# A change to a kernel

A Trainium2 kernel in raw Bass. Each change is traced through the code before it is run; then its result is given, and at the end why.

## The inputs

From the reference program:

~~~python
D_MODEL = 1024
BATCH = 1
SEQ = 1024
DEPTH = 1
DEC_BATCH = 8
DEC_SEQ = 4
PAST_LEN = 4096
PAGE_SIZE = 128
HEAD_DIM = 64
ATT_WIDTH = D_MODEL // 2
ATT_HEADS = ATT_WIDTH // HEAD_DIM
ATT_BRANCHES = ((128, 1), (512, 4), (2048, 16))
ATT_WINDOW = max(w for w, _ in ATT_BRANCHES)
ATT_SCALE = HEAD_DIM ** -0.5
HGRN_WIDTH = D_MODEL // 2
HGRN_DK = 128
HGRN_DV = 128
HGRN_HEADS = HGRN_WIDTH // HGRN_DK
HGRN_CHUNK = 64
MIX_WIDTH = ATT_WIDTH + HGRN_WIDTH
IN_SPLITS = (ATT_WIDTH, ATT_WIDTH, ATT_WIDTH, HGRN_WIDTH, HGRN_WIDTH, HGRN_WIDTH, HGRN_WIDTH)
IN_COLS = sum(IN_SPLITS)
N_KEYS = 128
N_EXPERTS = N_KEYS * N_KEYS
PEER_HEADS = 8
PEER_DKEY = 256
PEER_TOPK = 16
PEER_BLOCK = 128
EPS = 1e-6
kernel_name = "hybrid_dilated_attn_hgrn2_peer_step"
_drawn_inputs = setup_inputs
def setup_inputs(seed: int = 0) -> dict:
    key = jax.random.key(seed)
    ks = jax.random.split(key, 20)
    f32 = jnp.float32
    win_buf = min(ATT_WINDOW, PAST_LEN)
    nrm = lambda k, shape, s: jax.random.normal(k, shape, f32) * s
    return {
        "x_prompt": nrm(ks[0], (BATCH, SEQ, D_MODEL), 1.0),
        "x_sample": nrm(ks[1], (DEC_BATCH, DEC_SEQ, D_MODEL), 1.0),
        "cache_k_win": nrm(ks[2], (DEPTH, DEC_BATCH, win_buf, ATT_HEADS, HEAD_DIM), 1.0),
        "cache_v_win": nrm(ks[3], (DEPTH, DEC_BATCH, win_buf, ATT_HEADS, HEAD_DIM), 1.0),
        "state_hgrn": nrm(ks[4], (DEPTH, DEC_BATCH, HGRN_HEADS, HGRN_DK, HGRN_DV), 0.5),
        "norm1_w": 1.0 + nrm(ks[5], (DEPTH, D_MODEL), 0.02),
        "w_in": nrm(ks[6], (DEPTH, D_MODEL, IN_COLS), D_MODEL ** -0.5),
        "hgrn_norm_w": 1.0 + nrm(ks[7], (DEPTH, HGRN_DV), 0.02),
        "hgrn_lb_logits": nrm(ks[8], (DEPTH + 1, HGRN_WIDTH), 0.1),
        "w_out": nrm(ks[9], (DEPTH, MIX_WIDTH, D_MODEL), MIX_WIDTH ** -0.5),
        "norm2_w": 1.0 + nrm(ks[10], (DEPTH, D_MODEL), 0.02),
        "peer_wq": nrm(ks[11], (DEPTH, D_MODEL, PEER_HEADS * PEER_DKEY), D_MODEL ** -0.5),
        "peer_sub_keys": nrm(ks[12], (DEPTH, PEER_HEADS, 2, N_KEYS, PEER_DKEY // 2), (PEER_DKEY // 2) ** -0.5),
        "peer_u": nrm(ks[13], (DEPTH, N_EXPERTS, D_MODEL), D_MODEL ** -0.5),
        "peer_v": nrm(ks[14], (DEPTH, N_EXPERTS, D_MODEL), 0.5),
        "norm_f_w": 1.0 + nrm(ks[15], (D_MODEL,), 0.02),
    }
def setup_inputs(seed=0):
    import zlib
    import numpy as np
    out = dict(_drawn_inputs(seed))
    spreads = {}
    factors = {}
    for name, (base, spread) in spreads.items():
        noise = np.random.default_rng([zlib.crc32(name.encode()), seed]).standard_normal(out[name].shape)
        drawn = base * np.exp(spread * noise) if base else spread * noise
        out[name] = __import__('jax').numpy.asarray(drawn.astype(out[name].dtype))
    for name, factor in factors.items():
        out[name] = (out[name] * factor).astype(out[name].dtype)
    return out
~~~

## The kernel

This version passes the check below. Parts that the changes do not touch are left out, as marked.

~~~python
from contextlib import ExitStack
import concourse.bass as bass
from concourse import mybir
F32 = mybir.dt.float32
F16 = mybir.dt.float16
I32 = mybir.dt.int32
U32 = mybir.dt.uint32
ALU = mybir.AluOpType
ACT = mybir.ActivationFunctionType
AX = mybir.AxisListType
P = 128
D = 1024
DC = D // P
SEQ = 1024
SB, ST = 8, 4
NS = SB * ST
T = SEQ + NS
TT = SEQ // P
SL = 352
NSL = T // SL
H, DH = 8, 64
G, DK = 4, 128
NB = 2048
EPS = 1e-6
EXPERTS = 16384
PH, PK, TOPK = 8, 128, 16
# ... lines 27 to 30 left out
NCOL = NKEY + NS
CH = 32
NCH = SEQ // CH
FQ, FK, FHQ, FHF, FHG = range(5)
# ... lines 35 to 53 left out
W_SCALE = 16.0
# ... lines 55 to 67 left out
def shift_window(sp, x, n, windows_shifted):
    name, b, quarter = ("k", "v")[n % 2], n // 8, n // 2 % 4
# ... lines 70 to 73 left out
class Rows:
    def __init__(self, nc, c, m, x, half, name):
        sem = lambda n: c.enter_context(nc.semaphore(f"{name}_{n}"))
        self.half, self.table = half, x["experts"]
        self.slots, self.sums, self.row = m["row_slots"], m["row_sums"], m["x_row"]
        self.index, self.weight = m["row_index"], m["row_weight"]
        self.dots, self.acts, self.scaled = m["row_dots"], m["row_acts"], m["row_scaled"]
# ... lines 81 to 89 left out
    def dot(self, dve, k):
# ... lines 91 to 96 left out
        dve.tensor_tensor_reduce(self.slots[:, s, 0:D], self.slots[:, s, 0:D], self.row, 1.0, 0.0,
                                 ALU.mult, ALU.add, self.dots[:, s:s + 1]).then_inc(self.dot_ready, 1)
    def scale(self, act, k):
# ... lines 100 to 105 left out
        act.activation(self.scaled[:, s:s + 1], self.acts[:, s:s + 1], ACT.Copy,
                       scale=self.weight[:, self.half, k:k + 1]).then_inc(self.scale_ready, 1)
    def add(self, dve, k):
# ... lines 109 to 113 left out
        dve.scalar_tensor_tensor(out=total, in0=self.slots[:, s, D:2 * D], scalar=self.scaled[:, s:s + 1], in1=total,
                                 op0=ALU.mult, op1=ALU.add).then_inc(self.row_added, 1)
def flat(ap):
    return ap.rearrange("p a b -> p (a b)")
def build(nc, x):
    with ExitStack() as whole:
        arena = whole.enter_context(nc.sbuf_tensor("arena", [P, WORDS], F32))
        psum = whole.enter_context(nc.psum_tensor("psum", [P, 8, 512], F32))
        consts = whole.enter_context(nc.sbuf_tensor("consts", [P, 288], F32))
        def at(word, *shape):
            n = 1
            for s in shape:
                n *= s
            v = arena[:, word:word + n]
            if len(shape) == 2:
                v = v.rearrange("p (a b) -> p a b", a=shape[0])
            if len(shape) == 3:
                v = v.rearrange("p (a b c) -> p a b c", a=shape[0], b=shape[1])
            return v
# ... lines 133 to 159 left out
def project_in(nc, x, m, kv_out, windows_shifted, bias_loaded):
    psum, xn, feat, at = m["psum"], m["xn"], m["feat"], m["at"]
    parts = xn.bitcast(F16).rearrange("p c (k t) -> p c k t", k=2)
    with ExitStack() as c:
        sem = lambda n: nc.alloc_semaphore(name=n)
        word = W0
# ... lines 166 to 181 left out
        squared = sem("squared")
# ... lines 183 to 194 left out
        def _(sp):
# ... lines 196 to 205 left out
            sp.dma_start(m["bias"], x["bias_prompt"]).then_inc(bias_loaded, 16)
# ... lines 207 to 212 left out
        def _(pool):
            pool.memset(m["ones"], 1.0).then_inc(consts_ready, 1)
            pool.memset(m["ident"], 0.0).then_inc(consts_ready, 1)
# ... lines 216 to 219 left out
            pool.memset(m["eps"], EPS).then_inc(consts_ready, 1)
# ... lines 221 to 224 left out
        def _(act):
            for q in range(DC):
# ... lines 227 to 229 left out
                act.activation(sq[:, q % 2, :], xn[:, q, :], ACT.Square).then_inc(squared, 1)
# ... lines 231 to 235 left out
            for s in range(NSL):
                last = act.activation(rstd[:, s * SL:(s + 1) * SL], psum[:, s, 0:SL], ACT.Sqrt,
                                      bias=m["eps"], scale=1.0 / D)
# ... lines 239 to 250 left out
        def _(pe):
            pe.wait_ge(consts_ready, 6)
            for q in range(DC):
                pe.wait_ge(squared, q + 1)
# ... lines 255 to 293 left out
        def _(dve):
# ... lines 295 to 322 left out
            with dve.Fori(0, 5) as i:
                for p in range(2):
                    for j in range(2):
                        dve.wait_ge(group_ready, i * 4 + 2 * p + j + 1)
                        dve.sem_inc(settled["dve"], 1)
                        for s in range(NSL):
                            last = dve.tensor_scalar(
                                m["arena"][:, bass.ds(F0 + i * (4 * T) + (2 * p + j) * T + s * SL, SL)],
                                psum[:, 3 * j + s, 0:SL], kscale[:, bass.ds(i, 1)], None, ALU.mult)
# ... lines 332 to 334 left out
            for i in range(2):
                for p in range(2):
                    for t in range(9):
# ... lines 338 to 340 left out
                        dst = (m["v"], m["hi"])[i]
# ... lines 342 to 345 left out
def attend_prompt(nc, x, m, kv_out, windows_shifted, bias_loaded):
    psum, at = m["psum"], m["at"]
    with ExitStack() as c:
        sem = lambda n: nc.alloc_semaphore(name=n)
        word = W0
        bias = m["bias"]
        probs = at(word, 2, SEQ); word += 2 * SEQ
        turned = at(word, 2, SEQ); word += 2 * SEQ
# ... lines 354 to 359 left out
        inv = at(word, 2, 2); word += 4
# ... lines 361 to 369 left out
        out_copied = sem("out_copied")
# ... lines 371 to 376 left out
        before = [sum(pieces[:n]) for n in range(BLOCKS + 1)]
# ... lines 378 to 385 left out
        def _(pe):
            for turns in range(H // 2 // PAIRS):
                def scores(n):
                    pair, half, i = n // (2 * TT), n % 2, tile[n]
                    r = slice(64 * half, 64 * half + 64)
# ... lines 391 to 398 left out
                def turn(n):
                    i = tile[n]
                    pe.wait_ge(exp_ready, turns * BLOCKS + n + 1)
                    for b in range(pieces[n]):
                        pe.wait_ge(piece_copied, turns * PIECES + before[n] + b + SPARE - 1)
                        for k in range(4 * b, min(i + 1, 4 * b + 4)):
                            last = pe.transpose(psum[:, 4 + (before[n] + b) % 2, (k % 4) * P:(k % 4 + 1) * P],
                                                probs[:, n % 2, k * P:(k + 1) * P], m["ident"])
                        last.then_inc(piece_ready, 1)
                def values(n):
                    pair, half, i = n // (2 * TT), n % 2, tile[n]
                    pe.wait_ge(piece_copied, turns * PIECES + before[n + 1] + SPARE)
                    pe.wait_ge(out_copied, turns * TILES + n // 2 + 1)
                    for k in range(i + 1):
                        last = pe.matmul(psum[64 * half:64 * half + 64, 6 + n // 2 % 2, 0:P],
                                         at(V0 + k * 512 + turns * (PAIRS * P) + pair * P + 64 * half, 64),
# ... lines 415 to 417 left out
                    pe.matmul(psum[64 * half:64 * half + 64, 6 + n // 2 % 2, P:2 * P], m["ones"][:, 0:64],
# ... lines 419 to 428 left out
        def _(dve):
            dve.sem_inc(scores_read, 2)
            dve.wait_ge(bias_loaded, 16)
            for turns in range(H // 2 // PAIRS):
                def add_bias(n):
# ... lines 434 to 437 left out
                    dve.tensor_tensor_reduce(probs[:, n % 2, 0:width], scores[:, 0:width],
                                             bias[:, SEQ - width:SEQ], 1.0, LOWEST, ALU.add, ALU.max,
# ... lines 440 to 443 left out
                def share(n):
                    dve.wait_ge(exp_ready, turns * BLOCKS + n + 1)
                    dve.wait_ge(values_ready, turns * BLOCKS + n + 1)
                    dve.reciprocal(inv[:, n // 2 % 2, n % 2:n % 2 + 1], total[:, n // 2 % 2, n % 2:n % 2 + 1])
                    dve.drain()
                    dve.tensor_scalar(shares[:, n % 2, :], m["ident"], inv[:, n // 2 % 2, n % 2:n % 2 + 1], None,
                                      ALU.mult).then_inc(share_ready, 1)
                def scale_out(t):
# ... lines 452 to 455 left out
                    dve.tensor_tensor(at(XT0 + i * P + pair * T + turns * (PAIRS * T), P), psum[:, 6 + t % 2, 0:P],
                                      spread[:, t % 2, :], ALU.mult).then_inc(out_copied, 1)
# ... lines 458 to 466 left out
        def _(act):
            act.sem_inc(piece_copied, SPARE)
            act.sem_inc(out_copied, 2)
            act.sem_inc(values_ready, 2)
            for turns in range(H // 2 // PAIRS):
                def exps(n):
                    width = (tile[n] + 1) * P
                    act.wait_ge(max_ready, turns * BLOCKS + n + 1)
                    act.activation(probs[:, n % 2, 0:width], probs[:, n % 2, 0:width], ACT.Exp,
                                   bias=neg_top[:, n % 2, :],
# ... lines 477 to 490 left out
def hgrn(nc, x, m, windows_shifted):
    psum, at, feat, mix, hi = m["psum"], m["at"], m["feat"], m["mix"], m["hi"]
    GT = 4 * T
    with ExitStack() as c:
        sem = lambda n: nc.alloc_semaphore(name=n)
        q, b, gate = feat[:, FHQ, :, :], feat[:, FHF, :, :], feat[:, FHG, :, :]
        word = W0
        k = mix[:, 4:8, :]
        ek = at(word, G, T); word += GT
        causal = at(word, P); word += P
        causal_s = at(word, NS); word += NS
        only = at(word, SB); word += SB
        hnorm = at(word, 1); word += 1
        carry = at(word, G, NCH + 1); word += G * (NCH + 1)
        carry_s = at(word, 2, G * SB).rearrange("p a (g b) -> p a g b", g=G); word += 2 * G * SB
        state = at(word, 4, G, P); word += 4 * G * P
        sum_state = at(word, 2, G, P); word += 2 * G * P
# ... lines 508 to 515 stand in the diff
        k_tok = at(V0, 9, 512)
        hi_only = m["arena"][0:NS, W0:W0 + SB * 512].rearrange("p (b n) -> p b n", b=SB)
        loaded = sem("hgrn_loaded")
        step_act = sem("hgrn_act")
        step_dve = sem("hgrn_dve")
        keys_scaled = sem("hgrn_keys_scaled")
        turn_ready = sem("hgrn_turn_ready")
        turn_copied = sem("hgrn_turn_copied")
        pair_ready = sem("hgrn_pair_ready")
        masked_ready = sem("hgrn_masked_ready")
        masked_used = sem("hgrn_masked_used")
        update_ready = sem("hgrn_update_ready")
        update_read = sem("hgrn_update_read")
        state_ready = sem("hgrn_state_ready")
# ... lines 530 to 536 stand in the diff
        half_mixed = sem("half_mixed")
        part_added = sem("part_added")
        part_stored = [sem(f"part_stored{i}") for i in range(2)]
        block = c.enter_context(nc.Block())
        @block.sync
        def _(sp):
            for dst, name in ((causal, "causal"), (causal_s[0:NS], "causal_s"), (only[0:NS], "only"),
                              (hnorm, "hgrn_norm"), (state_s, "state")):
# ... lines 545 to 554 left out
            sp.wait_ge(step_dve, 1)
            sp.dma_start(w_half, x["w_out"][:, 0:4, :]).then_inc(w_half_loaded, 16)
            for t in range(9):
                rows = P if t < TT else NS
                sp.wait_ge(part_added, t + 1)
                sp.dma_start(x["h_part"][t * P:t * P + rows, :], part_tile[0:rows, t % 2, :]).then_inc(part_stored[t % 2], 16)
                if t + 2 < 9:
                    load_x(t + 2)
# ... lines 563 to 572 stand in the diff
            act.activation(ek, eq, ACT.Exp, scale=-1.0).then_inc(step_act, 1)
            act.drain()
            act.activation(eq, eq, ACT.Exp)
            act.activation(carry[:, :, 1:], carry[:, :, 1:], ACT.Exp)
            act.activation(carry_s, carry_s, ACT.Exp).then_inc(step_act, 1)
            for t in range(9):
# ... lines 579 to 584 stand in the diff
                if n >= 4:
                    act.wait_ge(out_ready, n - 3)
                for g in range(G):
# ... lines 588 to 595 stand in the diff
            for t in range(9):
                rows = P if t < TT else NS
                if t >= 2:
                    pe.wait_ge(turn_copied, t - 1)
                for g in range(G):
                    last = pe.transpose(psum[0:rows, t % 2, g * P:(g + 1) * P], k[:, g, t * P:t * P + rows],
                                        m["ident"])
                last.then_inc(turn_ready, 1)
            pe.wait_ge(turn_copied, 9)
# ... lines 605 to 616 stand in the diff
                    rows = slice(CH * j, CH * j + CH)
                    for g in range(G):
# ... lines 619 to 624 stand in the diff
                    if t == 0:
                        pe.wait_ge(w_half_loaded, 16)
                    else:
                        pe.wait_ge(part_added, t)
                for s in range(2):
                    last = pe.matmul(psum[0:rows, s, :], mix[:, q, t * P:t * P + rows], w_half[:, q, s * 512:(s + 1) * 512],
                                     start=q == 0, stop=q == 3)
                if q == 3:
                    last.then_inc(half_mixed, 1)
            pairs_and_updates(0)
            for t in range(TT):
                if t + 1 < TT:
                    pairs_and_updates(t + 1)
# ... lines 638 to 643 stand in the diff
                last.then_inc(masked_used, 1)
                for j in range(4):
                    n = 4 * t + j
                    pe.wait_ge(state_ready, n + 1)
                    for g in range(G):
                        last = pe.matmul(psum[:, 3, g * P + CH * j:g * P + CH * j + CH], state[:, n % 4, g, :],
                                         q[:, g, n * CH:n * CH + CH], start=False, stop=j == 3,
# ... lines 651 to 665 stand in the diff
                          masked[0:NS, g, 0:NS], start=g == 0, stop=False, skip_group_check=True)
            pe.wait_ge(step_dve, 3)
            for g in range(G):
                for s in range(SB):
                    last = pe.matmul(psum[:, 3, g * NS + ST * s:g * NS + ST * s + ST], state_s[:, g, s, :],
                                     q[:, g, SEQ + ST * s:SEQ + ST * s + ST], start=False, stop=s == SB - 1,
                                     skip_group_check=True)
            last.then_inc(out_ready, 1)
            for n in range(2 * G):
                g, half = divmod(n, 2)
                if n < 4:
                    pe.wait_ge(update_read, 4 * NCH)
                else:
                    pe.wait_ge(update_read, 4 * NCH + n - 3)
                last = pe.matmul(psum[:, 4 + n % 4, :].rearrange("p (b v) -> p b v", b=4),
# ... lines 681 to 702 stand in the diff
            mid, mid_s = CH // 2 - 1, ST // 2 - 1
            chunks = b[:, :, 0:SEQ].rearrange("p g (n c) -> p g n c", c=CH)
            chunks_s = b[:, :, SEQ:T].rearrange("p g (n c) -> p g n c", c=ST)
            for g in range(G):
                dve.tensor_tensor(eq[:, g, 0:SEQ].rearrange("p (n c) -> p n c", c=CH), chunks[:, g],
                                  chunks[:, g, :, mid:mid + 1].broadcast_to([P, NCH, CH]), ALU.subtract)
                dve.tensor_tensor(eq[:, g, SEQ:T].rearrange("p (n c) -> p n c", c=ST), chunks_s[:, g],
                                  chunks_s[:, g, :, mid_s:mid_s + 1].broadcast_to([P, SB, ST]), ALU.subtract)
            dve.drain()
            ends = eq[:, :, 0:SEQ].rearrange("p g (n c) -> p g n c", c=CH)[:, :, :, CH - 1]
            ends_s = eq[:, :, SEQ:T].rearrange("p g (n c) -> p g n c", c=ST)[:, :, :, ST - 1]
            dve.tensor_copy(carry[:, :, NCH], ends[:, :, NCH - 1])
            dve.memset(carry[:, :, 0], 1.0)
            dve.tensor_tensor(carry[:, :, 1:NCH], ends[:, :, 0:NCH - 1], chunks[:, :, 1:NCH, mid], ALU.add)
            dve.tensor_copy(carry_s[:, 0], chunks_s[:, :, :, mid_s])
            dve.tensor_copy(carry_s[:, 1], ends_s)
            dve.drain()
            dve.tensor_scalar(eq, eq, 40.0, -40.0, ALU.min, ALU.max)
            dve.drain().then_inc(step_dve, 1)
            dve.wait_ge(step_act, 1)
            dve.memset(sum_state[:, 0], 0.0)
            dve.tensor_tensor(k, k, ek, ALU.mult)
            dve.drain().then_inc(keys_scaled, 1)
            dve.wait_ge(step_act, 2)
# ... lines 727 to 735 stand in the diff
                dve.wait_ge(part_loaded[t % 2], 16 * (t // 2 + 1))
                if t >= 2:
                    dve.wait_ge(part_stored[t % 2], 16 * (t // 2))
                dve.tensor_tensor(part_tile[0:rows, t % 2, :], x_part[0:rows, t % 2, :],
                                  psum[0:rows, 0:2, :].rearrange("p a b -> p (a b)"), ALU.add).then_inc(part_added, 1)
            for t in range(TT):
                dve.wait_ge(pair_ready, t + 1)
                if t >= 1:
                    dve.wait_ge(masked_used, t)
                dve.tensor_tensor(masked, psum[:, 2, :].rearrange("p (g t) -> p g t", g=G),
                                  causal.unsqueeze(1).broadcast_to([P, G, P]), ALU.mult).then_inc(masked_ready, 1)
                for j in range(4):
                    n = 4 * t + j
                    dve.wait_ge(update_ready, n + 1)
                    if n >= 1:
                        dve.wait_ge(update_read, G * n)
                        dve.wait_ge(state_ready, n)
                    for g in range(G):
                        dve.scalar_tensor_tensor(out=sum_state[:, (n + 1) % 2, g, :], in0=sum_state[:, n % 2, g, :],
# ... lines 755 to 807 stand in the diff
    ROUND = 4
    with ExitStack() as c:
        sem = lambda n: c.enter_context(nc.semaphore(n))
        word = W0
        q_apart = at(word, 4 * SB, NS).rearrange("p (c b) r -> p c b r", c=4); word += 4 * SB * NS
        k_new = at(word, 4, NS); word += 4 * NS
        bias = at(word, 2, NCOL); word += 2 * NCOL
# ... lines 815 to 817 left out
        top = at(word, 2, 1); neg_top = at(word + 2, 2, 1); total = at(word + 4, 2, 1); inv = at(word + 6, 2, 1)
# ... lines 819 to 822 left out
        f, k, silus = feat[:, FHF, :, :], mix[:, 4:8, :], (feat[:, FHQ, :, :], feat[:, FHG, :, :])
        word = F0 + 4 * NKEY + KT * 512
        resets = at(word, T); word += T
        logits = at(word, 2, G); word += 2 * G
        lbt = at(word, 8, G); word += 8 * G
        assert word <= F0 + 8 * T
# ... lines 829 to 840 left out
        turn_ready = sem("sample_turn_ready")
# ... lines 842 to 847 left out
        def _(sp):
            sp.dma_start(bias, x["bias_sample"]).then_inc(constants_loaded, 16)
# ... lines 850 to 866 left out
            for b in range(ROUND, SB):
                load_keys(b)
            for b in range(2, SB):
                load_vals(b)
        @block.gpsimd
        def _(pool):
            pool.memset(q_apart, 0.0).then_inc(zeroed, 1)
            pool.tensor_copy(k_new, feat[:, FK, :, SEQ:T]).then_inc(new_ready, 1)
        @block.tensor
        def _(pe):
# ... lines 877 to 888 left out
            def turn(r):
# ... lines 890 to 892 left out
                for k in range(KT + 1):
                    cols = P if k < KT else NS
                    last = pe.transpose(psum[0:cols, 4 + k // 4, (k % 4) * P:(k % 4 + 1) * P],
                                        probs[:, r, k * P:k * P + cols], m["ident"])
                last.then_inc(turn_ready, 1)
# ... lines 898 to 906 left out
            def turn_out(r):
                pe.wait_ge(out_read, r + 1)
                for q in range(4):
                    last = pe.transpose(psum[:, 2 * r, q * P:(q + 1) * P], out_tok[:, q * P:(q + 1) * P], m["ident"])
                last.then_inc(out_turned, 1)
            pe.wait_ge(new_ready, 9)
            for b in range(SB):
# ... lines 914 to 920 left out
        def _(dve):
            dve.wait_ge(zeroed, 1)
            for h in range(H):
                r = slice(64 * (h % 2), 64 * (h % 2) + 64)
                dve.tensor_copy(q_apart[r, h // 2, :, ST * h:ST * h + ST],
                                feat[r, FQ, h // 2, SEQ:T].rearrange("p (b i) -> p b i", b=SB)).then_inc(new_ready, 1)
# ... lines 927 to 933 left out
            dve.tensor_tensor(lbt[:, 3, :], lbt[:, 1, :], lbt[:, 2, :], ALU.add)
            dve.drain()
            dve.reciprocal(lbt[:, 4, :], lbt[:, 3, :])
# ... lines 937 to 939 left out
            dve.tensor_scalar(lbt[:, 6, :], lbt[:, 5, :], -1.0, 1.0, ALU.mult, ALU.add)
            dve.drain()
            dve.wait_ge(decay_act, 2)
            for g in range(G):
                dve.tensor_scalar(f[:, g, :], f[:, g, :], lbt[:, 6, g:g + 1], lbt[:, 5, g:g + 1], ALU.mult, ALU.add)
            dve.drain()
            dve.tensor_scalar(k, f, -1.0, 1.0, ALU.mult, ALU.add)
            dve.drain().then_inc(decay_dve, 1)
            def sum_decays():
                dve.wait_ge(decay_act, 3)
                for g in range(G):
                    dve.tensor_tensor_scan(f[:, g, :], resets, f[:, g, :], 0.0, ALU.mult, ALU.add)
                dve.drain()
            def add_bias(r):
                dve.wait_ge(keys_used, ROUND * r + ROUND)
                scores = psum[:, 2 * r:2 * r + 2, :].rearrange("p a b -> p (a b)")
                dve.tensor_tensor_reduce(probs[:, r, :], scores[:, 0:NCOL], bias[:, r, :], 1.0, LOWEST,
                                         ALU.add, ALU.max, top[:, r, :])
                dve.drain()
                dve.tensor_scalar(neg_top[:, r, :], top[:, r, :], -1.0, None, ALU.mult).then_inc(max_ready, 1)
            def normalize(r):
                dve.wait_ge(exp_ready, r + 1)
                dve.reciprocal(inv[:, r, :], total[:, r, :])
                dve.drain()
                dve.tensor_scalar(probs[:, r, :], probs[:, r, :], inv[:, r, :], None,
                                  ALU.mult).then_inc(probs_ready, 1)
            def write_out(r):
# ... lines 967 to 971 left out
                new = slice(SEQ + ROUND * ST * r, SEQ + ROUND * ST * (r + 1))
                for h in range(H):
                    rows, q = slice(64 * (h % 2), 64 * (h % 2) + 64), h // 2
                    own = psum[rows, 2 * r, q * P:(q + 1) * P].rearrange("p (b h i) -> p b h i", b=ROUND, h=H)
                    dve.tensor_copy(mix[rows, q, new].rearrange("p (b i) -> p b i", b=ROUND),
                                    own[:, :, h, :]).then_inc(out_done, 1)
            add_bias(0)
            normalize(0)
            sum_decays()
            add_bias(1)
            normalize(1)
# ... lines 983 to 986 left out
        def _(act):
# ... lines 988 to 991 left out
            def copy_turned(r):
                act.wait_ge(turn_ready, r + 1)
# ... lines 994 to 1011 left out
def project_out(nc, x, m):
    psum, at, arena, mix = m["psum"], m["at"], m["arena"], m["mix"]
# ... lines 1014 to 1016 left out
    def tile_of(part, rows_part, t, b):
        cols = P if t < TT else NS
# ... lines 1019 to 1021 left out
    with ExitStack() as c:
        sem = lambda n: c.enter_context(nc.semaphore(n))
        scores = at(0, 9, HALVES * PK)
        word = DC * T
# ... lines 1026 to 1050 left out
        turn_ready = sem("normed_turned")
# ... lines 1052 to 1060 left out
        stored = sem("scores_stored")
# ... lines 1062 to 1064 left out
        def _(sp):
# ... lines 1066 to 1086 left out
            def store_scores(i):
                sp.wait_ge(score_copied, i * 6 + 3 + 6)
                sp.dma_start(x["scores"][:, :, bass.ds(i * 2 * PK, 2 * PK)],
                             arena[:, 0:9 * HALVES * PK].rearrange("p (t n) -> p t n", t=9)[
                                 :, :, bass.ds(i * 2 * PK, 2 * PK)]).then_inc(stored, 16)
# ... lines 1092 to 1099 left out
            sp.wait_ge(stored, 16 * PH)
# ... lines 1101 to 1106 left out
        def _(pe):
# ... lines 1108 to 1118 left out
            def turn(t):
# ... lines 1120 to 1126 left out
                last.then_inc(turn_ready, 1)
# ... lines 1128 to 1168 left out
        def _(dve):
# ... lines 1170 to 1179 left out
            for t in range(9):
# ... lines 1181 to 1185 left out
                dve.tensor_tensor(h_tile[0:rows, t % 2, :], x_tile[0:rows, t % 2, :],
                                  psum[0:rows, 2 * (t % 2):2 * (t % 2) + 2, :].rearrange("p a b -> p (a b)"),
                                  ALU.add).then_inc(added, 1)
# ... lines 1189 to 1191 left out
                if t >= 2:
                    dve.wait_ge(turn_ready, t - 1)
# ... lines 1194 to 1234 left out
        def _(act):
            for t in range(9):
# ... lines 1237 to 1240 left out
                act.activation(ms[0:rows, t:t + 1], ms[0:rows, t:t + 1], ACT.Sqrt, bias=m["eps"][0:rows],
                               scale=1.0 / D).then_inc(rms_ready, 1)
                act.wait_ge(turn_ready, t + 1)
# ... lines 1244 to 1266 left out
HALF = P // 2
def gate_units():
    units, group = [], 0
    for tile, first in [(TT, 17)] + [(t, 16 * t - 8) for t in range(2, TT)]:
        rows = NS if tile == TT else P
        for token in range(0, rows, 8):
            half = 0 if tile == TT else 1 + 2 * (tile - 2) + token // HALF
# ... lines 1274 to 1284 left out
def expert_inputs(nc, x, m, expert_loaded, expert_gates_loaded):
    psum, at = m["psum"], m["at"]
# ... lines 1287 to 1294 left out
    with ExitStack() as c:
        sem = lambda n: c.enter_context(nc.semaphore(n))
        word = 0
# ... lines 1298 to 1308 left out
        gate = at(word, PH, 16); iota_i = at(word, P).bitcast(I32); word += P
# ... lines 1310 to 1621 left out
        def _(act):
# ... lines 1623 to 1627 left out
            def low_hots(unit):
                act.wait_ge(picks_copied, order[unit["tile"]] + 1)
                turned = turned_picks[:, order[unit["tile"]] % 2]
                for i in range(4 * unit["groups"]):
# ... lines 1632 to 1634 left out
                    last = act.activation(hots[:, unit["buffer"], i, 2, :], hots[:, unit["buffer"], i, 1, :], ACT.Copy,
                                          scale=turned[:, 4, token:token + 1])
                    if i % 4 == 3:
                        last.then_inc(low_hots_ready, 1)
            def copy_gates(unit):
                for j in range(unit["groups"]):
                    g, token = unit["group"] + j, unit["token"] + 4 * j
                    act.wait_ge(gates_ready, g + 1)
                    half, in_half = unit["half"], token % HALF
                    if in_half == 0 and half >= 2:
                        act.wait_ge(gates_stored, 16 * STORES * (half - 1))
# ... lines 1646 to 1649 left out
            for n in range(PK):
# ... lines 1651 to 1661 left out
                act.activation(acts[:, n % 2, :].rearrange("p (k n) -> p k n", k=2),
                               psum[:, 2 * (n % 2):2 * (n % 2) + 2, 0:SLD], ACT.Gelu,
                               scale=1.0 / W_SCALE).then_inc(gelu_done, 1)
                for j in range(len(TILES)):
                    if TOP_STEPS[j][EXP_PIECE] == n:
                        rows = NS if TILES[j] == TT else P
                        act.wait_ge(gate_ready, j + 1)
                        act.activation(gate[0:rows], gate[0:rows], ACT.Exp).then_inc(exp_done, 1)
            for k in TICKS[PK - 1]:
                rows_of.scale(act, k)
def expert_outputs(nc, x, m, windows_shifted, loaded, gates_loaded):
    psum, at = m["psum"], m["at"]
    GROUPS = PK // PER
    with ExitStack() as c:
        sem = lambda n: c.enter_context(nc.semaphore(n))
        v, acts, gates = slots = expert_slots(at)
        h_tile = at(0, 9, D)
        word = PER * (D + 3 * TD)
# ... lines 1680 to 1706 left out
        summed = sem("y_summed")
# ... lines 1708 to 1713 left out
        def _(sp):
# ... lines 1715 to 1724 left out
            sp.dma_start(h_tile[:, 0:TT, :], x["h"][0:SEQ, :].rearrange("(t p) d -> p t d", p=P)).then_inc(h_loaded, 16)
            sp.dma_start(h_tile[0:NS, TT, :], x["h"][SEQ:T, :]).then_inc(h_loaded, 16)
# ... lines 1727 to 1740 left out
        def _(pe):
# ... lines 1742 to 1757 left out
            for t in range(2, 9):
                rows = P if t < TT else NS
                at0 = (t - 2) * P
                if t >= 4:
                    pe.wait_ge(summed, t - 1)
# ... lines 1763 to 1767 left out
        def _(dve):
# ... lines 1769 to 1796 left out
            def add_chunk(n):
# ... lines 1798 to 1800 left out
                dve.tensor_tensor(y, y, psum[:, b:b + 2, 0:SLD], ALU.add).then_inc(chunk_added, 1)
# ... lines 1802 to 1829 left out
            for t in range(9):
# ... lines 1831 to 1833 left out
                if t < 2:
                    dve.tensor_tensor(y_tile[:, t, :], m["row_sums"][:, t, :], h_tile[:, t, :], ALU.add).then_inc(summed, 1)
                else:
                    dve.wait_ge(turned, t - 1)
                    dve.scalar_tensor_tensor(out=y_tile[0:rows, t % 4, :],
                                             in0=psum[0:rows, 2 * (t % 2):2 * (t % 2) + 2, :].rearrange("p a b -> p (a b)"),
                                             scalar=1.0 / H_SCALE, in1=h_tile[0:rows, t, :],
                                             op0=ALU.mult, op1=ALU.add).then_inc(summed, 1)
# ... lines 1842 to 1845 left out
        def _(act):
# ... lines 1847 to 1858 left out
            for t in range(9):
                rows = P if t < TT else NS
                act.wait_ge(summed, t + 1)
                act.activation(junk[0:rows], y_tile[0:rows, t % 4, :], ACT.Square, accum_out=ms[0:rows, t:t + 1])
                act.drain()
                act.activation(ms[0:rows, t:t + 1], ms[0:rows, t:t + 1], ACT.Sqrt, bias=m["eps"][0:rows],
                               scale=1.0 / D).then_inc(rms_ready, 1)
# ... lines 1866 to 1967 left out
~~~

## The check

Each version is built for the chip and then run in the instruction-level simulator with its race detector on. The run must end, and the outputs must be finite and agree with the reference within bounds. A version can fail by a data race, a semaphore race, a deadlock, NaN or inf, wrong values, a read of memory that it has not written, or a refusal by the build. The simulator fills memory that was never written with NaN and refuses most reads of bytes that still belong to an earlier tile.

## Change 1, to the kernel above

~~~diff
--- before.py
+++ after.py
@@ -508,8 +508,9 @@
         masked = at(word, G, P); word += G * P
         x_part = at(word, 2, D); word += 2 * D
         part_tile = at(word, 2, D); word += 2 * D
+        root = at(word, 2, G * P); word += 2 * G * P
+        inv = at(word, G * P); word += G * P
         assert word <= WORDS, word
-        mean = ek[:, 0, :]
         eq = at(F0, G, T)
         state_s = at(F0 + GT, G, SB * P).rearrange("p g (b v) -> p g b v", b=SB)
         w_half = at(F0 + FHF * GT, 4, D)
@@ -530,7 +531,11 @@
         out_ready = sem("hgrn_out_ready")
         out_copied = sem("hgrn_out_copied")
         squared = sem("hgrn_squared")
-        scaled = sem("hgrn_scaled")
+        summed = sem("hgrn_summed")
+        rooted = sem("hgrn_rooted")
+        normalized = sem("hgrn_normalized")
+        final_ready = sem("hgrn_final_ready")
+        state_s_ready = sem("hgrn_state_s_ready")
         stored = sem("hgrn_stored")
         w_half_loaded = sem("w_out_half_loaded")
         part_loaded = [sem(f"x_part_loaded{i}") for i in range(2)]
@@ -563,10 +568,12 @@
                 shift_window(sp, x, SHIFTS - 9 + t, windows_shifted)
             for i in range(2):
                 sp.wait_ge(part_stored[i], 16 * (5 - i))
-            sp.wait_ge(step_dve, 4)
+            sp.wait_ge(final_ready, 1)
             sp.dma_start(x["hgrn_p"], sum_state[:, NCH % 2]).then_inc(stored, 16)
-            sp.dma_start(x["hgrn_s"], state_s).then_inc(stored, 16)
-            sp.wait_ge(stored, 32)
+            for g in range(G):
+                sp.wait_ge(state_s_ready, g + 1)
+                sp.dma_start(x["hgrn_s"][:, g], state_s[:, g]).then_inc(stored, 16)
+            sp.wait_ge(stored, 16 * (1 + G))
         @block.scalar
         def _(act):
             act.wait_ge(step_dve, 1)
@@ -579,6 +586,18 @@
                 rows = P if t < TT else NS
                 act.wait_ge(turn_ready, t + 1)
                 act.copy(k_tok[0:rows, t, :], psum[0:rows, t % 2, :]).then_inc(turn_copied, 1)
+            def square(t):
+                cols = P if t < TT else NS
+                act.wait_ge(out_copied, t + 1)
+                act.activation(eq[:, :, t * P:t * P + cols], psum[:, 3, 0:G * cols].rearrange("p (g t) -> p g t", g=G),
+                               ACT.Square).then_inc(squared, 1)
+            def take_root(t):
+                cols = G * P if t < TT else G * NS
+                act.wait_ge(summed, t + 1)
+                if t >= 2:
+                    act.wait_ge(normalized, t - 1)
+                act.activation(root[:, t % 2, 0:cols], psum[:, 2, 0:cols], ACT.Sqrt, bias=m["eps"],
+                               scale=1.0 / DK).then_inc(rooted, 1)
             for n in range(NCH):
                 if n >= 1:
                     act.wait_ge(update_read, G * n)
@@ -588,8 +607,16 @@
                     last = act.activation(state[:, n % 4, g, :], sum_state[:, n % 2, g, :], ACT.Copy,
                                           scale=carry[:, g, n:n + 1])
                 last.then_inc(state_ready, 1)
-            act.wait_ge(step_dve, 5)
-            act.activation(mean, mean, ACT.Sqrt).then_inc(step_act, 1)
+                if n >= 5 and n % 4 == 1:
+                    t = n // 4 - 1
+                    if t >= 1:
+                        take_root(t - 1)
+                    square(t)
+            take_root(TT - 2)
+            square(TT - 1)
+            take_root(TT - 1)
+            square(TT)
+            take_root(TT)
         @block.tensor
         def _(pe):
             pe.wait_ge(keys_scaled, 1)
@@ -605,12 +632,6 @@
             pe.wait_ge(step_dve, 2)
             def pairs_and_updates(t):
                 tok = slice(t * P, (t + 1) * P)
-                if t >= 1:
-                    pe.wait_ge(masked_ready, t)
-                for g in range(G):
-                    last = pe.matmul(psum[:, 2, g * P:(g + 1) * P], k[:, g, tok], q[:, g, tok],
-                                     start=True, stop=True)
-                last.then_inc(pair_ready, 1)
                 for j in range(4):
                     if t >= 1:
                         pe.wait_ge(update_read, G * (4 * t + j - 3))
@@ -619,6 +640,19 @@
                         last = pe.matmul(psum[:, 4 + j, g * P:(g + 1) * P], k_tok[rows, t, g * P:(g + 1) * P],
                                          hi[rows, t, g * P:(g + 1) * P], start=True, stop=True)
                     last.then_inc(update_ready, 1)
+                if t >= 1:
+                    pe.wait_ge(masked_ready, t)
+                if t >= 3:
+                    pe.wait_ge(rooted, t - 2)
+                for g in range(G):
+                    last = pe.matmul(psum[:, 2, g * P:(g + 1) * P], k[:, g, tok], q[:, g, tok],
+                                     start=True, stop=True)
+                last.then_inc(pair_ready, 1)
+            def sum_squares(t):
+                cols = P if t < TT else NS
+                pe.wait_ge(squared, t + 1)
+                pe.matmul(psum[:, 2, 0:G * cols].rearrange("p (g t) -> p g t", g=G), m["ones"],
+                          eq[:, :, t * P:t * P + cols], start=True, stop=True).then_inc(summed, 1)
             def half_mix(t, q):
                 rows = P if t < TT else NS
                 if q == 0:
@@ -638,6 +672,7 @@
                 pe.wait_ge(masked_ready, t + 1)
                 if t >= 1:
                     pe.wait_ge(out_copied, t)
+                    pe.wait_ge(squared, t)
                 for g in range(G):
                     last = pe.matmul(psum[:, 3, g * P:(g + 1) * P], hi[:, t, g * P:(g + 1) * P], masked[:, g, :],
                                      start=g == 0, stop=False, skip_group_check=True)
@@ -651,15 +686,21 @@
                                          skip_group_check=True)
                     last.then_inc(out_ready, 1)
                     half_mix(t, j)
-            for quarter in range(4):
-                half_mix(TT, quarter)
+                    if j == 1 and t >= 1:
+                        if t + 1 < TT:
+                            pe.wait_ge(masked_ready, t + 2)
+                        sum_squares(t - 1)
             tok = slice(SEQ, T)
             pe.wait_ge(masked_ready, TT)
+            pe.wait_ge(rooted, TT - 1)
             for g in range(G):
                 last = pe.matmul(psum[0:NS, 2, g * NS:(g + 1) * NS], k[:, g, tok], q[:, g, tok],
                                  start=True, stop=True)
             last.then_inc(pair_ready, 1)
+            for quarter in range(4):
+                half_mix(TT, quarter)
             pe.wait_ge(masked_ready, TT + 1)
+            sum_squares(TT - 1)
             pe.wait_ge(out_copied, TT)
             for g in range(G):
                 pe.matmul(psum[:, 3, g * NS:(g + 1) * NS], hi[0:NS, TT, g * P:(g + 1) * P],
@@ -681,22 +722,9 @@
                                  k_tok[0:NS, TT, g * P:(g + 1) * P],
                                  hi_only[:, 4 * half:4 * half + 4, g * P:(g + 1) * P], start=True, stop=True)
                 last.then_inc(update_ready, 1)
-            pe.wait_ge(squared, 1)
-            pe.wait_ge(update_read, G * NCH + 2 * G)
-            for s in range(NSL):
-                for g in range(G):
-                    last = pe.matmul(psum[32 * g:32 * g + 32, 4 + s, 0:SL], m["ones"][:, 0:32],
-                                     eq[:, g, s * SL:(s + 1) * SL], start=True, stop=True)
-            last.then_inc(turn_ready, 1)
-            pe.wait_ge(step_dve, 6)
-            pe.wait_ge(part_added, 9)
-            for g in range(G):
-                if g >= 2:
-                    pe.wait_ge(scaled, g - 1)
-                for s in range(NSL):
-                    last = pe.matmul(psum[:, 4 * (g % 2) + s, 0:SL], masked[:, g, :],
-                                     mean[:, s * SL:(s + 1) * SL], start=True, stop=True)
-                last.then_inc(turn_ready, 1)
+                if n == 3:
+                    pe.wait_ge(rooted, TT)
+                    sum_squares(TT)
         @block.vector
         def _(dve):
             dve.wait_ge(loaded, 16 * 5)
@@ -727,9 +755,25 @@
             dve.tensor_tensor(q, q, eq, ALU.mult)
             dve.drain().then_inc(step_dve, 1)
             def copy_out(t):
-                dve.wait_ge(out_ready, 4 * t + 4)
-                dve.tensor_copy(mix[:, 4:8, t * P:(t + 1) * P],
-                                psum[:, 3, :].rearrange("p (g t) -> p g t", g=G)).then_inc(out_copied, 1)
+                cols = P if t < TT else NS
+                dve.wait_ge(out_ready, min(4 * t + 4, 4 * TT + 1))
+                dve.scalar_tensor_tensor(out=mix[:, 4:8, t * P:t * P + cols],
+                                         in0=psum[:, 3, 0:G * cols].rearrange("p (g t) -> p g t", g=G), scalar=hnorm,
+                                         in1=gate[:, :, t * P:t * P + cols],
+                                         op0=ALU.mult, op1=ALU.mult).then_inc(out_copied, 1)
+            def normalize(t):
+                cols = P if t < TT else NS
+                dve.wait_ge(rooted, t + 1)
+                dve.reciprocal(inv[:, 0:G * cols], root[:, t % 2, 0:G * cols])
+                dve.drain()
+                o = mix[:, 4:8, t * P:t * P + cols]
+                dve.tensor_tensor(o, o, inv[:, 0:G * cols].rearrange("p (g t) -> p g t", g=G),
+                                  ALU.mult).then_inc(normalized, 1)
+            def prepare_sample(g):
+                dve.tensor_tensor(state_s[:, g], state_s[:, g], carry_s[:, 0, g].unsqueeze(2).broadcast_to([P, SB, P]),
+                                  ALU.mult)
+                for s in range(2 * g, 2 * g + 2):
+                    dve.tensor_scalar(hi_only[:, s, :], hi[0:NS, TT, :], only[0:NS, s:s + 1], None, ALU.mult)
             def add_part(t):
                 rows = P if t < TT else NS
                 dve.wait_ge(half_mixed, t + 1)
@@ -755,53 +799,44 @@
                                                  scalar=carry[:, g, n:n + 1], in1=psum[:, 4 + j, g * P:(g + 1) * P],
                                                  op0=ALU.mult, op1=ALU.add).then_inc(update_read, 1)
                     if j == 0 and t >= 1:
+                        if t >= 2:
+                            normalize(t - 2)
                         copy_out(t - 1)
                         add_part(t - 1)
+                if 1 <= t < 1 + G:
+                    prepare_sample(t - 1)
+                if t == G:
+                    dve.drain().then_inc(step_dve, 1)
+            dve.wait_ge(pair_ready, TT + 1)
+            dve.wait_ge(masked_used, TT)
+            dve.tensor_tensor(masked[0:NS, :, 0:NS], psum[0:NS, 2, 0:P].rearrange("p (g t) -> p g t", g=G),
+                              causal_s[0:NS].unsqueeze(1).broadcast_to([NS, G, NS]), ALU.mult).then_inc(masked_ready, 1)
             copy_out(TT - 1)
             add_part(TT - 1)
-            add_part(TT)
+            normalize(TT - 2)
             dve.wait_ge(update_read, G * NCH)
             for g in range(G):
                 final = sum_state[:, NCH % 2, g, :]
                 dve.tensor_scalar(final, final, carry[:, g, NCH:NCH + 1], None, ALU.mult)
-            dve.wait_ge(masked_used, TT)
-            dve.wait_ge(pair_ready, TT + 1)
-            dve.tensor_tensor(masked[0:NS, :, 0:NS], psum[0:NS, 2, 0:P].rearrange("p (g t) -> p g t", g=G),
-                              causal_s[0:NS].unsqueeze(1).broadcast_to([NS, G, NS]), ALU.mult).then_inc(masked_ready, 1)
-            dve.tensor_tensor(state_s, state_s, carry_s[:, 0].unsqueeze(3).broadcast_to([P, G, SB, P]), ALU.mult)
-            for s in range(SB):
-                dve.tensor_scalar(hi_only[:, s, :], hi[0:NS, TT, :], only[0:NS, s:s + 1], None, ALU.mult)
-            dve.drain().then_inc(step_dve, 1)
-            dve.wait_ge(out_ready, 4 * TT + 1)
-            dve.tensor_copy(mix[:, 4:8, SEQ:T],
-                            psum[:, 3, 0:P].rearrange("p (g t) -> p g t", g=G)).then_inc(out_copied, 1)
+            dve.drain().then_inc(final_ready, 1)
+            add_part(TT)
+            normalize(TT - 1)
+            copy_out(TT)
             for n in range(2 * G):
                 g, half = divmod(n, 2)
                 dve.wait_ge(update_ready, NCH + n + 1)
                 dve.tensor_tensor(state_s[:, g, 4 * half:4 * half + 4, :], state_s[:, g, 4 * half:4 * half + 4, :],
                                   psum[:, 4 + n % 4, :].rearrange("p (b v) -> p b v", b=4),
                                   ALU.add).then_inc(update_read, 1)
-            dve.drain()
-            dve.tensor_tensor(state_s, state_s, carry_s[:, 1].unsqueeze(3).broadcast_to([P, G, SB, P]), ALU.mult)
-            dve.drain().then_inc(step_dve, 1)
-            dve.tensor_tensor(eq, mix[:, 4:8, :], mix[:, 4:8, :], ALU.mult)
-            for g in range(G):
-                dve.tensor_copy(masked[:, g, :], m["ident"][:, 32 * g:32 * g + 1].broadcast_to([P, P]))
-            dve.drain().then_inc(squared, 1)
-            dve.scalar_tensor_tensor(out=mix[:, 4:8, :], in0=mix[:, 4:8, :], scalar=hnorm, in1=gate,
-                                     op0=ALU.mult, op1=ALU.mult)
-            dve.wait_ge(turn_ready, 10)
-            dve.tensor_scalar(mean.rearrange("p (k n) -> p k n", k=NSL), psum[:, 4:4 + NSL, 0:SL], 1.0 / DK, EPS,
-                              ALU.mult, ALU.add)
-            dve.drain().then_inc(step_dve, 1)
-            dve.wait_ge(step_act, 3)
-            dve.reciprocal(mean, mean)
-            dve.drain().then_inc(step_dve, 1)
-            for g in range(G):
-                dve.wait_ge(turn_ready, 10 + g + 1)
-                o = mix[:, 4 + g, :].rearrange("p (k n) -> p k n", k=NSL)
-                dve.tensor_tensor(o, o, psum[:, 4 * (g % 2):4 * (g % 2) + NSL, 0:SL], ALU.mult).then_inc(scaled, 1)
-            dve.wait_ge(scaled, G)
+                if n == 6:
+                    normalize(TT)
+                if half:
+                    dve.drain()
+                    dve.tensor_tensor(state_s[:, g], state_s[:, g],
+                                      carry_s[:, 1, g].unsqueeze(2).broadcast_to([P, SB, P]),
+                                      ALU.mult).then_inc(state_s_ready, 1)
+            dve.wait_ge(normalized, 9)
+            dve.wait_ge(state_s_ready, G)
 def attend_sample(nc, x, m):
     psum, at, feat, mix = m["psum"], m["at"], m["feat"], m["mix"]
     KT = NKEY // P
~~~

### Trace

1. The hunks in order.
- Allocation: `root` (2×512 words) and `inv` (512 words) are added after `part_tile`, and `mean` goes.
- Semaphores: `scaled` goes; `summed`, `rooted`, `normalized`, `final_ready` and `state_s_ready` come.
- SP: it waits `final_ready`, then stores `hgrn_s` per group.
- ACT: `square` reads bank 3 into `eq`; `take_root` reads bank 2 into `root`.
- PE: pairs follow updates, `sum_squares` writes bank 2, and new waits on `rooted` and `squared` appear. Sample pairs precede `half_mix(TT)`, and the old tail on banks 4-7 and 0-3 goes.
- DVE: `copy_out` fuses norm weight and gate; `normalize` and `prepare_sample` are spread over the loop; the tail is rebuilt.

2. Space. The printed hgrn words sum to 4224+128+32+8+1+132+64+2048+1024+512+2048+2048 = 12269, and 13805 with the new 1536. `W0` and `WORDS` are left out, so the assert cannot be evaluated. This remains the one open item.

3. Bank 2, middle trip t=3. PE issues `pairs_and_updates(4)`. Its pairs wait `masked_ready` 4 and `rooted` 2. The last sum there was `sum_squares(1)`, issued in trip 2, whose reader `take_root(1)` brings `rooted` to 2. At j=1, PE waits `masked_ready` 5, so DVE has read pairs(4), and `sum_squares(2)` may overwrite. For pairs(1) and pairs(2) no sum has been issued yet, and pairs(3) waits `rooted` 1, which matches `sum_squares(0)` from trip 1.

4. Bank 2, last trip. In trip 7 no pairs run, so what keeps `sum_squares(6)` off bank 2 while `take_root(5)` reads it? It waits `squared` 7. ACT runs `take_root(5)` and then `square(6)` at n=29, and the ScalarE queue is strict FIFO (the Trainium skill, PSUM page), so the increment carried by `square(6)` follows the root's read. Sample pairs wait `rooted` 7, `sum_squares(7)` waits `masked_ready` 9, and `sum_squares(8)` at n=3 waits `rooted` 8. Every overwrite has its reader behind it.

5. Bank 3. DVE's `copy_out(t)` waits `out_ready` 4t+4 (33 for the sample). ACT's `square(t)` waits `out_copied` t+1, so DVE and ACT do not read together. PE's next overwrite waits `out_copied` t and `squared` t. For the sample, `squared` 8 is waited inside `sum_squares(7)`, before the matmuls into bank 3.

6. Can the new waits close a cycle at trip t? Take t=3.
- DVE n=12 does its update and raises `update_read` to 52, then enters `normalize(1)`, needing `rooted` 2.
- ACT at n=13 needs `update_read` 52 and `out_ready` 10, both available. `take_root(1)` needs `summed` 2, from PE trip 2 at j=1.
- That PE point needed `masked_ready` 4, which DVE raised at the head of its trip 3.
- `copy_out(2)` needs `out_ready` 12. PE's remaining trip 2 needs `state_ready` 12, from ACT n=11, which needs `update_read` 44 and `out_ready` 8. `square(2)` then gets `out_copied` 3, and PE trip 3 gets `squared` 3.

PE's updates for tile 4 wait `update_read` up to 64, meaning DVE n=15. That needs `state_ready` 15 from ACT n=14, which needs `out_ready` 11. No loop closes.

7. First trips. ACT n=5 gives t=0 and calls only `square(0)`, which waits `out_copied` 1 from DVE trip 1. That needs `out_ready` 4 from PE trip 0. PE trip 0 waits on no square.

8. Tail.
- PE trip 7 issues `sum_squares(6)`. ACT's `take_root(6)` needs `summed` 7 and `normalized` 5, the latter from `normalize(4)` in DVE trip 6.
- PE issues sample pairs; DVE masks, does `copy_out(7)` and `add_part(7)`; PE `half_mix(8)` gets `part_added` 8.
- ACT `square(7)` gives `squared` 8, PE gives `summed` 8, and `take_root(7)` follows.
- DVE `normalize(7)` gets `rooted` 8. PE reaches `out_ready` 33 without it, and `copy_out(8)` gives `out_copied` 9.
- PE n=0..3 wait `update_read` 128, then `sum_squares(8)` waits `squared` 9. PE n=4 waits 129, from DVE n=0. DVE n=6 runs `normalize(8)` on `rooted` 9, and `take_root(8)` has `normalized` 7.

The tail drains completely.

9. `step_dve` now reaches 3 at trip t=4, after `prepare_sample(3)`, through a drain. The PE wait for 3 guards `state_s` and `hi_only`. No printed wait asks for 4, 5 or 6 any longer, and `turn_ready` beyond 9 and `step_act` 3 lost their waiters too. Lines outside the excerpts cannot be checked.

10. `hi_only` covers W0 to W0+4096, inside `ek` (4224 words). Does early writing destroy live keys? `ek` was last read by `dve.tensor_tensor(k, k, ek, ALU.mult)`, closed by `dve.drain().then_inc(keys_scaled, 1)`, and `mean` no longer lives there.

11. `eq` is overwritten by `square`. Its last reader, `dve.tensor_tensor(q, q, eq, ALU.mult)`, is drained before the loop, and ACT comes after `out_copied`. Each tile has its own columns. `copy_out(t)` overwrites k columns of tile t in `mix[:, 4:8]`; pairs(t) read them before `out_ready`, and the transposes finished earlier.

12. Same-engine hazards on DVE. `normalize` reads `mix` written by `copy_out` of that tile; the chain `out_copied`, `squared`, `summed`, `rooted` orders it. `inv` is written, drained, then read. Rewriting `inv` comes after later `update_read` waits or drains. `root[:, t % 2]` is rewritten only after `normalized` t-1, which is `normalize(t-2)`. In the state tail, `if half:` drains before the decay multiply.

13. Values. Old: raw o squared, mean + EPS, root, reciprocal, times o·hnorm·gate. New: `square` takes raw o from bank 3, and root is sqrt(sum/128 + `eps`). The same factors follow. Stationary `m["ones"]` must be 128 wide to fill all partitions. Its definition is not printed, but `project_in` reads full-partition sums and `consts` has 288 columns, which leaves room for 128+128.

14. Legality. `sum_squares` output is 4×128 fp32, one 2 KiB bank. `copy_out` has one PSUM tensor input, and `hnorm` is a pointer scalar. `carry_s[:, 0, g].unsqueeze(2)` is [P,8,1], broadcast against `state_s[:, g]` of [P,8,128]. `inv` and `root` slices both have G·cols columns, 128 for the sample.

15. SP. `final_ready` follows the drained scaling of `sum_state[:, 0]`. ACT's last read of that half (n=30) precedes DVE's n=31 write through `state_ready` 31. The `hgrn_s` stores wait 1 to 4, and the closing wait is 16·5 = 80 for five DMAs.

16. Weighing: no ordering, count or value fault was found. The riskiest new access is `sum_squares(6)` over bank 2 without a `rooted` wait, closed by `pe.wait_ge(squared, t + 1)` behind ACT's order. The residual risk is the unseen `WORDS` and unseen line references. The forecast is a pass.

Verdict before the run: it passes the check (chance of passing: 84 in 100).

### Result

The version passed the check. It also gave the right result on a Trainium2 chip.

## Why change 1 passed

A near version failed with a data race:

~~~text
PsumBankConflict: PSUM bank conflict (core 0): Activation READ(psum) and the earlier DVE READ(psum) both use PSUM bank 3, partitions 0-31, and nothing orders them: the earlier instruction is DVE instruction #608 and engine Activation is only synchronized with DVE instructions through #607.
[cut]
~~~

From that version to this one:

~~~diff
--- before.py
+++ after.py
@@ -589,5 +589,5 @@
             def square(t):
                 cols = P if t < TT else NS
-                act.wait_ge(out_ready, min(4 * t + 4, 4 * TT + 1))
+                act.wait_ge(out_copied, t + 1)
                 act.activation(eq[:, :, t * P:t * P + cols], psum[:, 3, 0:G * cols].rearrange("p (g t) -> p g t", g=G),
                                ACT.Square).then_inc(squared, 1)
~~~

Bank 3 is the place that could most easily have broken. Each output tile there now has two readers on two engines: `copy_out(t)` on DVE and `square(t)` on ACT.

In the near version both waited for the same `out_ready` count, `min(4 * t + 4, 4 * TT + 1)`. That orders each reader after PE's write but not after the other. Its message names an Activation READ and an earlier DVE READ of bank 3, with ACT synchronized only through DVE #607 while the read is #608. The pair is `square` and `copy_out`: they are the only printed ACT and DVE reads of bank 3 in `hgrn`, and the repair changes only the wait in `square`.

The passing line `act.wait_ge(out_copied, t + 1)` waits for the increment attached to the DVE read itself, so ACT starts after it completes. For t = 0 that is count 1; for the sample tile, 9. The next overwrite is held by PE's `out_copied` and `squared` waits.

The deciding rule is in the Trainium skill's PSUM page and in the message: two different engines may not touch one bank and quadrant together, two reads included. The page reports an error and mostly wrong data for colliding reads on the chip. The near version on the chip: not run.

The trace in hindsight. The forecast was right. Step 5 decided it: "`square(t)` waits `out_copied` t+1, so DVE and ACT do not read together". Step 16 nonetheless ranked bank 2 as riskiest.

Step 1 is false in "old tail on banks 4-7 and 0-3 goes": NSL is 1056 / 352 = 3, so the removed matmuls used banks 4-6 and 0-2.

Step 2 rested on the unprinted `WORDS`; the build that ran settles it. Step 13 guessed the width of `m["ones"]` from the 288 columns; the right result on the chip settles that the sums reach the partitions needed. Step 9's doubt about left-out lines is settled for this build by the pass.

To carry over. When a change gives a PSUM bank a second reader on another engine, check that one reader waits for the other's completion, not merely that both wait for the matmul that wrote it.
